# A change to a kernel

A Trainium2 kernel in raw Bass. Each change is traced through the code before it is run; then its result is given, and at the end why.

## The inputs

From the reference program:

~~~python
D_MODEL = 1024
BATCH = 1
SEQ = 512
DEPTH = 2
HEAD_DIM = 64
A_HEADS = 8
B_HEADS = 4
DILATED_CONFIGS = ((128, 1), (512, 4), (2048, 16))
MAX_WINDOW = 2048
Q_BLOCK = 128
A_WIDTH = A_HEADS * HEAD_DIM
B_QK_WIDTH = B_HEADS * 2 * HEAD_DIM
B_V_WIDTH = B_HEADS * 2 * HEAD_DIM
ATTN_IN = 3 * A_WIDTH + 2 * B_QK_WIDTH + B_V_WIDTH
ATTN_OUT = A_WIDTH + B_V_WIDTH
ATTN_SPLITS = (A_WIDTH, 2 * A_WIDTH, 3 * A_WIDTH, 3 * A_WIDTH + B_QK_WIDTH, 3 * A_WIDTH + 2 * B_QK_WIDTH)
LRU_WIDTH = D_MODEL
LRU_BLOCKS = 8
LRU_BLOCK_WIDTH = LRU_WIDTH // LRU_BLOCKS
LRU_C = 8.0
REC_CONV = 4
FFN_DIM = 3 * D_MODEL
FFN_CONV = 3
N_EVEN = (DEPTH + 1) // 2
N_ODD = DEPTH // 2
NORM_EPS = 1e-6
NEG_INF = -1e30
CHUNK = 64
A_HEADS_2 = 4
A_W = A_HEADS_2 * HEAD_DIM
A_LEFT_CHUNKS = 8
A_MAX_REL = 128
B_Q_LORA = 256
B_KV_LORA = 128
B_NOPE = 64
B_ROPE = 32
B_V = 64
ROPE_THETA = 10000.0
C_HEADS = 4
C_W = C_HEADS * HEAD_DIM
FORGET_BIAS_MEAN = 3.0
CONV_CH = 256
CONV_K = 31
N_BRANCH = 4
def setup_inputs(seed=0):
    out = dict(first_inputs(seed))
    for name, value in second_inputs(seed + 1).items():
        if name != "x":
            out[name + "_2"] = value
    return out
def setup_inputs(seed=0):
    import zlib
    import numpy as np
    out = dict(_drawn_inputs(seed))
    spreads = {}
    factors = {'a_q_norm': 8.0,
     'a_k_norm': 8.0,
     'b_q_norm': 3.624,
     'b_k_norm': 3.981,
     'b_sub_norm': 3.399,
     'b_lam_q1': 8.0,
     'rec_norm': 4.439,
     'rec_gate_a_b': 8.0,
     'rec_gate_x_b': 8.0,
     'ffn_conv_b': 4.51,
     'b_gate_2': 8.0,
     'rel_bias_2': 5.346,
     'g_q_lat_2': 8.0,
     'g_kv_lat_2': 8.0,
     'b_dw_2': 4.952,
     'g_conv_ln_2': 9.099,
     'b_conv_ln_2': 26.928,
     'b_forget_2': 34.472,
     'g_ffn_2': 2.755}
    for name, (base, spread) in spreads.items():
        noise = np.random.default_rng([zlib.crc32(name.encode()), seed]).standard_normal(out[name].shape)
        drawn = base * np.exp(spread * noise) if base else spread * noise
        out[name] = __import__('jax').numpy.asarray(drawn.astype(out[name].dtype))
    for name, factor in factors.items():
        out[name] = (out[name] * factor).astype(out[name].dtype)
    return out
~~~

## The kernel

This version passes the check below. Parts that the changes do not touch are left out, as marked.

~~~python
import math
from contextlib import ExitStack
import numpy as np
import concourse.bass as bass
from concourse import mybir
F32 = mybir.dt.float32
F32R = mybir.dt.float32r
I32 = mybir.dt.int32
ALU = mybir.AluOpType
ACT = mybir.ActivationFunctionType
P = 128
S = 512
# ... lines 13 to 15 left out
NRAW = 3
WIDE = 6
NETWORK = ((0, 8), (8, 16), (16, 24))
MIXED = (((0, 8), (8, 16), (16, 24), (24, 32)), ((0, 8), (8, 16), (16, 32)))
NPAIR = 3
# ... lines 21 to 27 stand in the diff
class Signal:
    def __init__(self, sem):
        self.sem, self.n, self.at = sem, 0, {}
    def tick(self, *events, by=1):
        self.n += by
        for event in events:
            self.at[event] = self.n
        return self.sem, by
class Blank:
    def then_inc(self, sem, by):
        pass
    def wait_ge(self, sem, value):
        pass
# ... lines 41 to 47 left out
    def wait_ge(self, signal, event=None):
        value = signal.n if event is None else signal.at[event] if self.counted else signal.at.get(event, 0)
        if self.seen.get(signal, 0) < value:
            self.seen[signal] = value
            self.on.wait_ge(signal.sem, value)
# ... lines 53 to 94 left out
def program(nc, x_in, small_in, fixed_in, heads_in, rel_in, pos_in, out):
    lay, nsmall = small_layout()
    ctx = ExitStack()
    with ctx:
# ... lines 99 to 112 left out
        hid = sb("hid", [P, 32, S], F32R)
# ... lines 114 to 120 left out
        tmp = sb("tmp", [P, 10, S])
        rp = sb("rp", [P, S])
        rt = sb("rt", [P, S])
# ... lines 124 to 129 left out
        banks = [ctx.enter_context(nc.psum_tensor(f"ps{i}", [P, S], F32)) for i in range(8)]
# ... lines 131 to 145 left out
        sp8, s1, s2, s3, s4 = (spb[:, i, :] for i in range(5))
# ... lines 147 to 158 left out
        product = signal("product")
# ... lines 160 to 162 left out
        high = signal("high")
# ... lines 164 to 167 left out
        low = signal("low")
        summed = signal("summed")
        inverse = signal("inverse")
        scaled = signal("scaled")
# ... lines 172 to 175 left out
        taps = signal("taps")
        vec = signal("vec")
# ... lines 178 to 208 left out
        def whole(w):
            kind, i = sources[w]
# ... lines 211 to 227 left out
        def put_group(key, name, layer, c0, k0):
# ... lines 229 to 245 left out
            freed[n21] = [(added, (key, "s3"))]
            freed[n22] = [(added, (key, "s1")), (w_low, place[key, "a22"])]
            freed[n12] = [(w_low, place[key, "a12"]), (added, (key, "s4"))]
        hid_flat = hid[:].rearrange("p a b -> p (a b)")
# ... lines 250 to 256 left out
            return hid_flat[:, at + 2048:at + 2816], hid_flat[:, at + 2816:at + 3584]
        def plain_hidden(k):
            return hi_lo(hid, k - 1 if k else 15)
        def network_banks(c):
# ... lines 261 to 266 stand in the diff
                steps += [("up", i, c) for c in range(c0 + (i > 0), c1)]
                if i + 1 < len(parts):
                    steps.append(("up", i + 1, c1))
                steps.append(("down", i, None))
            return steps
        extra = tmp[:, 0:2, :].rearrange("p a b -> p (a b)")[:, 0:768]
        def mat(name, layer, c0, kn=8, segs=None, lead=()):
            return [(name, (layer,) + lead, P * k, segs or [(c0, c0 + P)]) for k in range(kn)]
# ... lines 275 to 277 left out
        for c in range(8):
            y["first", c] = (hid[:, 8 * (c // 4) + c % 4, :], hid[:, 8 * (c // 4) + 4 + c % 4, :])
        for layer in range(2):
            for c, pair in enumerate([(hid[:, 0, :], hid[:, 2, :]), (hid[:, 1, :], hid[:, 3, :]), hi_lo(hid, 12),
# ... lines 282 to 284 left out
        def attention_steps(stage, units, beside, behind=None):
# ... lines 286 to 341 left out
        after = unit_steps(3)
# ... lines 343 to 345 left out
        for p, n, after in ((3, 3, unit_steps(4)), (4, 6, unit_steps(5)), (5, 10, vb_steps(0))):
# ... lines 347 to 354 left out
        after = unit_steps(7)
# ... lines 356 to 423 left out
        def tensor(T):
# ... lines 425 to 576 left out
            def qk(p, i, j):
                kind, half = pairs[p]
# ... lines 579 to 656 left out
            def group_of_products(key, name, layer, c0, k0, inner, places):
                if (key, "a11") not in place:
                    put_group(key, name, layer, c0, k0)
                kind, L = key[0], key[1]
                for m in PRODUCTS:
                    w, q = place[key, m], OPERAND[m]
                    T.wait_ge(w_low, w)
                    for p in range(2):
# ... lines 665 to 668 left out
                        elif m == "a12":
                            T.wait_ge(resid, (key, "a11", p))
                        elif m == "s3":
                            T.wait_ge(resid, (key, "s2", p))
                        elif m == "s4":
                            T.wait_ge(resid, (key, "s1", p))
                        else:
                            T.wait_ge(resid, (key, "s3", p))
                        for i in range(4):
                            c = inner + 2 * i
                            if q < 2:
                                T.wait_ge(low, ("hid_a", kind, L, c))
                            elif q < 4:
                                T.wait_ge(low, ("hid_b", kind, L, c + 1))
                            else:
                                T.wait_ge(low, ("hid_e", kind, L, c + 1))
# ... lines 685 to 693 left out
                        last.then_inc(*product.tick((key, m, p), *([("slab", w)] if p else [])))
# ... lines 695 to 707 left out
            def network(L, m):
                at_slab["ring"], at_slab["since"] = WIDE, len(raw_slot)
                at_slab["guard"] = [] if L else [(turned, ("first", 31, 0))]
                for what, part, c in in_turn(NETWORK):
                    if what == "up":
                        for half in range(2):
                            bank = (2 * c + half) % 6
# ... lines 715 to 721 stand in the diff
                        for g in range(2):
                            group_of_products(("down", L, part, g), "ffn_w_down", L, 512 * g, 8 * part, 8 * part,
                                              network_banks(8 * part + 8))
                    else:
                        for o in range(8):
                            bank = (0, 1, 2, 3)[o % 4]
                            linear(bank, ("down", L, 2, o), mat("ffn_w_down", L, P * o, 24)[16:24],
                                   [plain_hidden(k) for k in range(8)], lambda k: T.wait_ge(low, ("hid", L, 16 + k)))
                            free[bank] = (resid, ("down", L, 2, o))
                at_slab["ring"] = NRAW
            network(0, 1)
            def rec_x(c):
                bank = 2 * (c % 2) + 1
                linear(bank, ("rec_x", c), mat("rec_w_in", 0, 1024 + P * c), xr, x_chunk(2))
                free[bank] = (taps, ("rec", c))
# ... lines 737 to 740 left out
            def rec_1(c):
                pair = hi_lo(hid, 8 + c % 2)
                for bank, name, gate in ((4, "rec_a", "rec_gate_a_w"), (5, "rec_i", "rec_gate_x_w")):
                    linear(bank, (name, c), [(gate, (0, c), 0, [(0, P)])], [pair], lambda k: T.wait_ge(low, ("rec_x", c)))
                free[4], free[5] = (act, ("rec_a", c)), (vec, ("rec_g", c))
            def y_rec(k):
                if k < 6:
                    T.wait_ge(pool, ("rec_y", k))
                else:
                    T.wait_ge(low, ("rec_y", k))
# ... lines 751 to 772 left out
            def hybrid(L):
# ... lines 774 to 777 left out
                def plain(key, c0=0, segs=None):
# ... lines 779 to 784 left out
                def gated(n, c):
# ... lines 786 to 788 left out
                    linear(b2, ("proj", L, n, c), [("w_branch_2", (L, n), P * k, [(P * c, P * c + P)]) for k in range(2)],
                           [y[L, 2 * n], y[L, 2 * n + 1]], lambda k: T.wait_ge(low, ("y", L, 2 * n + k)))
# ... lines 791 to 795 left out
                for what, a in steps2:
# ... lines 797 to 801 left out
                    elif what == "latent_norms":
                        for which, lhs in enumerate((mean256, mean128)):
                            bk = next_bank(("latent_norm", L, which))
                            T.wait_ge(low, ("latent", L, which))
# ... lines 806 to 811 left out
                    elif what == "b_key":
# ... lines 813 to 816 left out
                        linear(bk, ("b_key", L, a), [("w_ukv_2", (L,), 0, [(128 * h, 128 * h + 64) for h in (2 * a, 2 * a + 1)])],
                               lat[2:3], lambda k: T.wait_ge(low, ("lat", L, 2)))
                        free[bk] = (vec, ("b_key", L, a))
                    elif what == "b_query":
                        q0 = 96 * a
                        bk = next_bank(("b_query", L, a))
                        linear(bk, ("b_query", L, a), [("w_uq_2", (L,), P * k, [(q0, q0 + 96), (q0 + 80, q0 + 96),
                                                                              (q0 + 64, q0 + 80)]) for k in range(2)],
                               lat[0:2], lambda k: T.wait_ge(low, ("lat", L, k)))
                        free[bk] = (vec, ("b_query", L, a))
                    elif what == "b_values":
# ... lines 828 to 834 left out
                        for half in range(2):
# ... lines 836 to 846 left out
                            t.then_inc(*product.tick(*done))
# ... lines 848 to 852 left out
                    elif what == "conv_mean":
                        T.wait_ge(low, ("conv_sum", L))
# ... lines 855 to 857 left out
                    elif what == "conv_var":
                        T.wait_ge(low, ("conv_square", L))
# ... lines 860 to 866 left out
                    elif what == "score":
                        u, c = a // NB, a // NB % 2
                        lanes = []
                        for k in range(2):
                            o = 64 * k
                            if u < 2:
                                if a % NB == 0:
                                    T.wait_ge(scaled, ("c_head", L, c))
                                    T.wait_ge(scaled, ("c_head", L, 2 + c))
# ... lines 876 to 884 left out
                            else:
                                p0 = 64 * k + 32 * c
                                if a % NB == 0:
                                    T.wait_ge(scaled, ("c_head", L, 4 + c))
                                    T.wait_ge(scaled, ("c_head", L, 6 + c))
# ... lines 890 to 907 left out
                for o in range(8):
                    bank = (0, 1, 2, 3)[o % 4]
                    linear(bank, ("w_o", L, o), mat("w_o_2", L, P * o), [(hid[:, k, :], hid[:, 16 + k, :]) for k in range(8)],
                           lambda k: T.wait_ge(low, ("merged", L, k)))
                    free[bank] = (resid, ("w_o", L, o))
                at_slab["ring"], at_slab["since"] = WIDE, len(raw_slot)
                at_slab["guard"] = [(turned, (L, 23, 0)), (turned, (L, 23, 1))]
                for what, part, c in in_turn(MIXED[L]):
                    c0, c1 = MIXED[L][part]
# ... lines 917 to 923 stand in the diff
                        for g in range(2):
                            group_of_products(("down2", L, part, g), "w_down_2", L, 512 * g, c0, c0, mixed_banks(c1))
                    else:
                        for o in range(8 - L):
                            bank = (0, 1, 2, 3)[o % 4]
                            linear(bank, ("down2", L, part, o), mat("w_down_2", L, P * o, 32)[c0:c1],
                                   [plain_hidden(k) for k in range(c1 - c0)],
                                   lambda k: T.wait_ge(low, ("hid2", L, c0 + k)))
                            free[bank] = (resid, ("down2", L, part, o))
# ... lines 933 to 935 left out
            def last_product(half, between):
# ... lines 937 to 939 left out
                for k in range(16):
# ... lines 941 to 949 left out
                    T.wait_ge(low, ("hid2", 1, 16 + k))
# ... lines 951 to 956 left out
                last.then_inc(*product.tick(group + (half,)))
# ... lines 958 to 989 left out
        def scalar(A):
            ac = A.on
            high_done = {"n": 0}
            def slab_high(n):
                kind, i = sources[n]
# ... lines 995 to 998 left out
                if n >= NPAIR:
                    A.wait_ge(product, ("slab", n - NPAIR))
# ... lines 1001 to 1070 left out
            def qk(p, i, j):
# ... lines 1072 to 1075 left out
                A.wait_ge(product, ("qk", p, i))
                if p:
                    A.wait_ge(summed, ("qk", p - 1, i))
                ac.activation(tmp[:, 4 + i, :], banks[pair_banks[p][i]][:], ACT.Square).then_inc(*squared.tick(("qk", p, i)))
# ... lines 1080 to 1082 left out
            def qk_turn(p):
                kind, half = pairs[p]
# ... lines 1085 to 1088 left out
            def values_out(group, event, bank0, dst):
                for b in (1, 3):
                    A.wait_ge(product, (group, "block", b))
# ... lines 1092 to 1107 left out
            for what, a in steps0:
# ... lines 1109 to 1114 left out
                elif what == "vb":
# ... lines 1116 to 1118 left out
                    if j:
                        A.wait_ge(product, ("vb", half, i))
# ... lines 1121 to 1126 left out
                elif what == "mix":
# ... lines 1128 to 1130 left out
                    else:
                        if a > 4:
                            A.wait_ge(mean, ("sub", a - 1))
                        ac.activation(tmp[:, 1, :], banks[4][:], ACT.Square).then_inc(*squared.tick(("sub", a)))
                elif what == "submean":
                    A.wait_ge(mean, ("sub", a))
                    if a > 4:
                        A.wait_ge(low, ("y", "first", a - 1))
# ... lines 1139 to 1147 left out
                if o:
                    square_chunk(1, o - 1)
            square_chunk(1, 7)
            def pair_high(kind, L, c, b):
                if c % 2 == 0:
                    A.wait_ge(vec, ("t1", kind, L, c))
                    take_high(hidden(c, "a")[0], b, ("hid_a", kind, L, c))
                else:
                    A.wait_ge(vec, ("t2", kind, L, c))
                    take_high(hidden(c, "b")[0], b, ("hid_b", kind, L, c))
                    A.wait_ge(vec, ("t4", kind, L, c))
                    take_high(hidden(c, "e")[0], extra, ("hid_e", kind, L, c))
            def group_weights(key, between):
                for f in PRODUCTS:
                    weights((key, f))
                    if f in between:
                        between[f]()
            def softplus():
                A.wait_ge(vec, "softplus_in")
                ac.activation(s2, s2, ACT.Exp, scale=-1.0).then_inc(*act.tick("softplus"))
            def network(L, m):
# ... lines 1169 to 1175 stand in the diff
                        A.wait_ge(vec, ("hid", L, c))
                        take_high(plain_hidden(c - 16)[0], g, ("hid", L, c))
                behind = None
                for what, part, c in in_turn(NETWORK):
                    if what == "up":
                        ahead = part > 0 and c == NETWORK[part][0]
                        for half in range(2):
                            ch, j = c + 24 * half, 2 * c + half
                            weights(("up", L, c, half))
                            if c == 0 and half == 0:
                                root(m)
# ... lines 1187 to 1198 stand in the diff
                                *act.tick(("up", L, c, half)))
                            if half == 0 and behind is not None:
                                if behind > 8:
                                    A.wait_ge(product, (("down", L, (behind - 1) // 8 - 1, 1), "a22", 1))
# ... lines 1203 to 1209 stand in the diff
                        if (L, c) == (0, 11):
                            softplus()
                        if (L, c) == (1, 13):
                            A.wait_ge(vec, "angles")
# ... lines 1214 to 1220 stand in the diff
                        for o in range(8):
                            weights(("down", L, 2, o))
                            if o:
                                square_chunk(m + 1, o - 1)
                        square_chunk(m + 1, 7)
            network(0, 1)
            def rec_gate(c):
                A.wait_ge(scaled, ("rec_g", c))
                ac.activation(att[:, c, :], banks[2 * (c % 2)][:], ACT.Gelu_apprx_tanh).then_inc(*act.tick(("rec_g", c)))
            def rec_in(c):
                A.wait_ge(scaled, ("rec_x", c))
                ac.activation(att[:, 8 + c, :], banks[2 * (c % 2) + 1][:], ACT.Identity, bias=col("rec_conv_b", c),
                              scale=col("rec_conv_w", 4 * c + 3)).then_inc(*act.tick(("rec_x", c)))
            def rec_high(c):
                A.wait_ge(taps, ("rec", c))
# ... lines 1236 to 1238 left out
            def rec_1(c):
                e = ring(c)[0]
                A.wait_ge(product, ("rec_a", c))
# ... lines 1242 to 1244 left out
                A.wait_ge(product, ("rec_i", c))
# ... lines 1246 to 1252 left out
            def rec_exp(c):
                e = ring(c)[0]
                A.wait_ge(act, ("rec_t", c))
                ac.activation(e, e, ACT.Exp, bias=s1[:, c:c + 1], scale=s1[:, c:c + 1]).then_inc(*act.tick(("rec_e", c)))
# ... lines 1257 to 1341 left out
            def hybrid(L):
# ... lines 1343 to 1355 left out
                for what, a in steps2:
# ... lines 1357 to 1359 left out
                    elif what == "latent":
                        weights(("latent", L, a))
                        A.wait_ge(scaled, ("latent", L, a))
                        ac.activation(att[:, 11 + a, :], att[:, 8 + a, :], ACT.Square).then_inc(*squared.tick(("latent", L, a)))
# ... lines 1364 to 1385 left out
                    elif what == "b_key":
                        weights(("b_key", L, a))
                        A.wait_ge(product, ("b_key", L, a))
                        copy(att[0:64, 13 + 2 * a, :], banks[bank_of["b_key", L, a]][64:128, :], ("b_key", L, a))
                    elif what == "b_values":
                        weights(("b_values", L))
                        A.wait_ge(product, ("b_values", L, 1))
                        copy(att[:, 21, :], banks[bank_of["b_values", L, 1]][:], ("b_values", L, 1))
                    elif what == "b_query":
                        weights(("b_query", L, a))
                        A.wait_ge(product, ("b_query", L, a))
                        copy(att[0:64, 8 + a, :], banks[bank_of["b_query", L, a]][0:64, :], ("b_query", L, a))
                    elif what == "d_input":
                        c, half = a
                        weights(("d", L, c, half))
                        if half:
                            A.wait_ge(scaled, ("d", L, c))
# ... lines 1403 to 1413 left out
                    elif what == "conv_square":
                        for c in range(2):
                            A.wait_ge(vec, ("centred", L, c))
                            ac.activation(tmp[:, 1 + c, :], dcon[:, c, :], ACT.Square).then_inc(*squared.tick(("conv", L, c)))
# ... lines 1418 to 1449 left out
                for c in range(8):
                    gated(3, c)
                    A.wait_ge(vec, ("gated_sum", L, 3, c))
                    take_high(hid[:, c, :], att[:, 8 + c, :], ("merged", L, c))
                m = 5 + 2 * L
                for o in range(8):
                    weights(("w_o", L, o))
                    if o:
                        square_chunk(m, o - 1)
# ... lines 1459 to 1465 stand in the diff
                        A.wait_ge(act, ("up2", L, c))
                        take_high(plain_hidden(c - plain)[0], b, ("hid2", L, c))
                behind = None
                for what, part, c in in_turn(MIXED[L]):
                    c0, c1 = MIXED[L][part]
                    if what == "up":
                        ahead = part > 0 and c == c0
                        weights(("up2", L, c))
                        if c == 0:
# ... lines 1475 to 1490 stand in the diff
                        behind = None
                    else:
                        for o in range(8):
                            weights(("down2", L, part, o))
# ... lines 1495 to 1500 left out
            for half in range(2):
# ... lines 1502 to 1504 left out
                ac.activation(tmp[:, 2, cols], hT[:, 7, cols], ACT.Square).then_inc(*squared.tick(("last", half)))
# ... lines 1506 to 1513 left out
        def vector(V):
# ... lines 1515 to 1517 left out
            def take_low(pair, src, event):
                V.wait_ge(high, event)
                ve.tensor_tensor(pair[1], src, pair[0].bitcast(F32), ALU.subtract).then_inc(*low.tick(event))
            def chunk(m, c):
                gname, g0 = gains[m]
                hi, lo = xr[c]
                if gname:
                    V.wait_ge(high, ("x", m, c))
                    ve.scalar_tensor_tensor(out=lo, in0=hT[:, c, :], scalar=col(gname, g0 + c), in1=hi.bitcast(F32),
                                            op0=ALU.mult, op1=ALU.subtract).then_inc(*low.tick(("x", m, c)))
# ... lines 1528 to 1544 left out
            def residuals(at, group, m, name=None):
                for o in range(8):
                    event = (name or group) + (o,)
                    V.wait_ge(product, group + (o,))
# ... lines 1549 to 1558 left out
            def slab_sums(upto):
                while sums_done["n"] < min(upto, len(sources)):
# ... lines 1561 to 1570 left out
                    if f in ("s2", "s4"):
                        V.wait_ge(added, (key, "s1" if f == "s2" else "s2"))
# ... lines 1573 to 1576 left out
            def pair_difference(kind, L, c, b):
                first, second = slice(0, 256), slice(256, 512)
                ve.tensor_tensor(b[:, second], b[:, first], b[:, second], ALU.subtract).then_inc(*vec.tick(("t1", kind, L, c)))
            def pair_sums(kind, L, c, b, other):
                first, second, t2 = slice(0, 256), slice(256, 512), extra[:, 0:256]
                ve.scalar_tensor_tensor(out=t2, in0=other[:, second], scalar=-1.0, in1=b[:, second], op0=ALU.mult,
                                        op1=ALU.subtract).then_inc(*vec.tick(("t2", kind, L, c)))
                V.wait_ge(vec, ("t2", kind, L, c))
                ve.scalar_tensor_tensor(out=extra[:, 256:512], in0=t2, scalar=-1.0, in1=other[:, first], op0=ALU.mult,
                                        op1=ALU.subtract).then_inc(*vec.tick(("t3", kind, L, c)))
                ve.scalar_tensor_tensor(out=extra[:, 512:768], in0=t2, scalar=-1.0, in1=b[:, first], op0=ALU.mult,
                                        op1=ALU.subtract).then_inc(*vec.tick(("t4", kind, L, c)))
# ... lines 1589 to 1596 left out
            def group_sums(key, places, between):
                first, second = slice(0, 256), slice(256, 512)
                g = key[3]
                def onto(o, cols, bank, op, *events):
                    V.wait_ge(resid, last_sum[o])
                    wide = cols == slice(0, S)
                    dst = hT[:, o, cols].rearrange("p (a b) -> p a b", b=256) if wide else hT[:, o, cols]
                    src = banks[bank][:, 0:256].unsqueeze(1).to_broadcast([P, 2, 256]) if wide else banks[bank][:, 0:256]
                    ve.tensor_tensor(dst, dst, src, op).then_inc(*resid.tick(*events))
                    last_sum[o] = events[0]
                for f in PRODUCTS:
                    for p in range(2):
                        o1, o2, bank = 4 * g + 2 * p, 4 * g + 2 * p + 1, places[2 * REGION[f] + p]
                        V.wait_ge(product, (key, f, p))
                        if f == "a11":
                            onto(o2, slice(0, S), bank, ALU.subtract, (key, "a11x", p))
                            onto(o1, second, bank, ALU.add, (key, "a11", p))
                        elif f == "s1":
                            onto(o2, second, bank, ALU.subtract, (key, f, p))
                        elif f == "s2":
                            onto(o1, second, bank, ALU.add, (key, f, p))
                        elif f == "a12":
                            onto(o1, first, bank, ALU.add, (key, f, p))
                        elif f == "s3":
                            onto(o2, second, bank, ALU.subtract, (key, f, p))
                        elif f == "s4":
                            onto(o1, second, bank, ALU.add, (key, f, p))
                        else:
                            onto(o2, first, bank, ALU.subtract, (key, f, p))
                    sums_for((key, f))
                    if f in between:
                        between[f]()
# ... lines 1629 to 1748 left out
            def qk_turn(p):
                kind, half = pairs[p]
# ... lines 1751 to 1821 left out
            def softplus():
# ... lines 1823 to 1826 left out
                ve.tensor_tensor(s2, apar, s1, ALU.max).then_inc(*vec.tick("softplus_in"))
# ... lines 1828 to 1837 left out
            def angles():
# ... lines 1839 to 1851 left out
                c1 = 6.28125
                c2 = float(np.float32(2 * math.pi - c1))
                c2 = float(np.frombuffer((np.frombuffer(np.float32(c2).tobytes(), np.uint32) & 0xFFFFF000).tobytes(), np.float32)[0])
                c3 = 2 * math.pi - c1 - c2
                for cc in (c1, c2, c3):
# ... lines 1857 to 1860 left out
                V.wait_ge(step)
                ve.tensor_scalar(ang, ang, -3.1415925, None, ALU.max).then_inc(*vec.tick("angles"))
            def network(L, m):
                wc = lay["ffn_conv_w"][0] + 144 * L
# ... lines 1865 to 1873 stand in the diff
                        take_low(plain_hidden(c - 16), g, ("hid", L, c))
                behind = None
                for what, part, c in in_turn(NETWORK):
                    if what == "up":
                        for half in range(2):
# ... lines 1879 to 1881 left out
                            scale(j % 6, ("up", L, c, half), m, ("up", L, c, half))
                            if half == 0 and behind is not None:
                                combine(behind)
                            b, ps = tmp[:, 4 + j % 6, :], banks[j % 6]
                            V.wait_ge(act, ("up", L, c, half))
# ... lines 1887 to 1890 left out
                            ve.scalar_tensor_tensor(
                                out=b[:, 2:S], in0=ps[:, 0:S - 2], scalar=small[:, wc + 3 * ch:wc + 3 * ch + 1],
                                in1=b[:, 2:S], op0=ALU.mult, op1=ALU.add).then_inc(*taps.tick(("up", L, c, half)))
                            if half == 0:
# ... lines 1895 to 1910 stand in the diff
                        if (L, c) == (0, 11):
                            softplus()
                        if (L, c) == (1, 11):
                            angles()
# ... lines 1915 to 1928 stand in the diff
                        residuals((0, 1, 2, 3) * 2, ("down", L, 2), m + 1)
            network(0, 1)
            def rec_taps(c):
                xc, ps = att[:, 8 + c, :], banks[2 * (c % 2) + 1]
# ... lines 1933 to 1937 left out
                ve.scalar_tensor_tensor(out=xc[:, 3:S], in0=ps[:, 0:S - 3], scalar=col("rec_conv_w", 4 * c),
                                        in1=xc[:, 3:S], op0=ALU.mult, op1=ALU.add).then_inc(*taps.tick(("rec", c)))
            def rec_low(c):
                if c >= 2:
                    V.wait_ge(product, ("rec_i", c - 2))
# ... lines 1943 to 1945 left out
            def rec_1(c):
                V.wait_ge(act, ("rec_i", c))
                V.wait_ge(taps, ("rec", c))
# ... lines 1949 to 2002 left out
            def hybrid(L):
                m = 4 + 2 * L
                def c_head(n):
                    V.wait_ge(product, ("c_head", L, n))
                    V.wait_ge(inverse, ("root", m))
                    ve.scalar_tensor_tensor(out=att[:, n, :], in0=banks[bank_of["c_head", L, n]][:],
                                            scalar=-0.125 if n % 4 < 2 else 1.0, in1=rt[:], op0=ALU.mult,
                                            op1=ALU.mult).then_inc(*scaled.tick(("c_head", L, n)))
# ... lines 2011 to 2017 left out
                def gated(n, c):
# ... lines 2019 to 2021 left out
                    V.wait_ge(product, ("proj", L, n, c))
# ... lines 2023 to 2035 left out
                for what, a in steps2:
# ... lines 2037 to 2100 left out
                    elif what == "conv_sum":
                        V.wait_ge(taps, ("conv", L, 0, 30))
# ... lines 2103 to 2153 left out
                    elif what == "tap":
                        c, n = a
                        w = col("w_dw", 62 * L + 31 * c + 30 - n)
                        if n == 0:
                            V.wait_ge(vec, ("u", L, c))
                            V.wait_ge(product, ("b_values", L, 1))
                            ve.tensor_scalar(dcon[:, c, :], uu[:, c, :], w, col("b_dw", 2 * L + c), ALU.mult, ALU.add).then_inc(
                                *taps.tick(("conv", L, c, 0)))
                        elif c == 0:
                            V.wait_ge(taps, ("conv", L, 0, n - 1))
                            ve.scalar_tensor_tensor(out=dcon[:, 0, n:S], in0=uu[:, 0, 0:S - n], scalar=w, in1=dcon[:, 0, n:S],
                                                    op0=ALU.mult, op1=ALU.add).then_inc(*taps.tick(("conv", L, 0, n)))
# ... lines 2166 to 2187 left out
                for c in range(8):
                    gated(3, c)
                    take_low((hid[:, c, :], hid[:, 16 + c, :]), att[:, 8 + c, :], ("merged", L, c))
                m = 5 + 2 * L
                residuals((0, 1, 2, 3) * 2, ("w_o", L), m)
                plain = MIXED[L][-1][0]
# ... lines 2194 to 2202 stand in the diff
                        V.wait_ge(act, ("up2", L, c))
                        take_low(plain_hidden(c - plain), b, ("hid2", L, c))
                behind = None
                for what, part, c in in_turn(MIXED[L]):
                    c0, c1 = MIXED[L][part]
# ... lines 2208 to 2236 stand in the diff
                        residuals((0, 1, 2, 3) * 2, ("down2", L, part), m + 1)
                    else:
                        last_residuals()
            for L in range(2):
                hybrid(L)
            for half in range(2):
                cols = slice(256 * half, 256 * half + 256)
                V.wait_ge(product, ("down2", 1, 2, 7, half))
# ... lines 2245 to 2261 left out
        def gpsimd(G):
# ... lines 2263 to 2282 left out
            def rec_4(c):
                q = tmp[:, 4 + c % 4, :]
                G.wait_ge(high, ("rec_y", c))
                gp.tensor_tensor(hid[:, 8 + c, :], q, hid[:, c, :].bitcast(F32), ALU.subtract).then_inc(
# ... lines 2287 to 2460 left out
        for engine in (tensor, scalar, vector, gpsimd, sync):
# ... lines 2462 to 2532 left out
~~~

## The check

Each version is built for the chip and then run in the instruction-level simulator with its race detector on. The run must end, and the outputs must be finite and agree with the reference within bounds. A version can fail by a data race, a semaphore race, a deadlock, NaN or inf, wrong values, a read of memory that it has not written, or a refusal by the build. The simulator fills memory that was never written with NaN and refuses most reads of bytes that still belong to an earlier tile.

## Change 1, to the kernel above

~~~diff
--- before.py
+++ after.py
@@ -21,7 +21,7 @@
 LAG = 2
 EPS = 1e-6
 BIG = 1e30
-PRODUCTS = ("a11", "s1", "a12", "s2", "s4", "s3", "a22")
+PRODUCTS = ("a11", "s1", "s2", "a12", "s3", "s4", "a22")
 REGION = {"a11": 0, "s1": 1, "s2": 2, "a12": 0, "s3": 2, "s4": 1, "a22": 2}
 OPERAND = {"a11": 0, "s1": 1, "a12": 2, "s4": 3, "s2": 4, "s3": 5, "a22": 6}
 LOG1P = [2.0 / (2 * i + 1) for i in range(9)]
@@ -261,6 +261,10 @@
             return [(2 * c + i) % 6 for i in (2, 3, 4, 5, 0, 1)]
         def mixed_banks(c):
             return [(c + i) % 6 for i in (1, 2, 3, 4, 0, 5)]
+        def network_chunk(c):
+            return tmp[:, 4 + 2 * c % 6, :] if c <= 16 and c % 2 == 0 else banks[2 * c % 6][:]
+        def mixed_chunk(L, c):
+            return tmp[:, 4 + c % 6, :] if c <= MIXED[L][-1][0] and c % 2 == 0 else banks[c % 6][:]
         def in_turn(parts):
             steps = []
             for i, (c0, c1) in enumerate(parts):
@@ -715,7 +719,14 @@
                             first = c == 0 and half == 0
                             linear(bank, ("up", L, c, half), mat("ffn_w_up", L, P * (c + 24 * half)), xr, x_chunk(m),
                                    between=square_sum if first and m == 1 else None)
-                            free[bank] = (taps, ("up", L, c, half))
+                            if half:
+                                free[bank] = (taps, ("up", L, c, half))
+                            elif c > 16:
+                                free[bank] = (low, ("hid", L, c))
+                            elif c % 2:
+                                free[bank] = (low, ("hid_b", "down", L, c))
+                            else:
+                                free[bank] = (vec, ("hid", L, c))
                             if first and m != 1:
                                 root(m)
                     elif part < 2:
@@ -917,7 +928,13 @@
                     if what == "up":
                         bank = c % 6
                         linear(bank, ("up2", L, c), mat("w_up_2", L, P * c), xr, x_chunk(5 + 2 * L))
-                        free[bank] = (scaled, ("up2", L, c))
+                        plain = MIXED[L][-1][0]
+                        if c > plain:
+                            free[bank] = (low, ("hid2", L, c))
+                        elif c % 2:
+                            free[bank] = (low, ("hid_b", "down2", L, c))
+                        else:
+                            free[bank] = (act, ("up2", L, c))
                         if c == 0:
                             root(5 + 2 * L)
                     elif c1 < 32:
@@ -1169,7 +1186,7 @@
                 bc = lay["ffn_conv_b"][0] + 48 * L
                 wc = lay["ffn_conv_w"][0] + 144 * L
                 def split(c):
-                    g = tmp[:, 4 + 2 * c % 6, :]
+                    g = network_chunk(c)
                     if c < 16:
                         pair_high("down", L, c, g)
                     else:
@@ -1187,12 +1204,12 @@
                             if ahead and half:
                                 weights((("down", L, part - 1, 0), "a11"))
                             A.wait_ge(scaled, ("up", L, c, half))
-                            if c >= 19:
-                                A.wait_ge(low, ("hid", L, c - 3))
-                            elif c >= 3 and c % 2:
+                            if c == 19:
+                                A.wait_ge(low, ("hid", L, 16))
+                            elif c >= 3 and c % 2 and c < 19:
                                 A.wait_ge(vec, ("t3", "down", L, c - 2))
                             elif c >= 3:
-                                A.wait_ge(low, ("hid_b", "down", L, c - 3))
+                                A.wait_ge(vec, ("hid", L, c - 3))
                             ac.activation(tmp[:, 4 + j % 6, :], banks[j % 6][:], ACT.Identity,
                                           bias=small[:, bc + ch:bc + ch + 1],
                                           scale=small[:, wc + 3 * ch + 2:wc + 3 * ch + 3]).then_inc(
@@ -1203,7 +1220,7 @@
                                 split(behind)
                         g = tmp[:, 4 + 2 * c % 6, :]
                         A.wait_ge(taps, ("up", L, c, 0))
-                        ac.activation(g, g, ACT.Gelu_apprx_tanh).then_inc(*act.tick(("gelu", L, c)))
+                        ac.activation(banks[2 * c % 6][:], g, ACT.Gelu_apprx_tanh).then_inc(*act.tick(("gelu", L, c)))
                         behind = c
                         if c == 23:
                             split(23)
@@ -1214,7 +1231,7 @@
                             ac.activation(rp[64:128, :], tmp[64:128, 2, :], ACT.Sin).then_inc(*act.tick("rope"))
                     elif part < 2:
                         c = 8 * part + 8
-                        group_weights(("down", L, part, 0), {"a12": lambda: split(c)})
+                        group_weights(("down", L, part, 0), {"s2": lambda: split(c)})
                         group_weights(("down", L, part, 1), {})
                         behind = None
                     else:
@@ -1459,7 +1476,7 @@
                 square_chunk(m, 7)
                 plain = MIXED[L][-1][0]
                 def split2(c):
-                    b = tmp[:, 4 + c % 6, :]
+                    b = mixed_chunk(L, c)
                     if c < plain:
                         pair_high("down2", L, c, b)
                     else:
@@ -1475,16 +1492,18 @@
                             root(m)
                         if ahead:
                             weights((("down2", L, part - 1, 0), "a11"))
-                        b = tmp[:, 4 + c % 6, :]
                         A.wait_ge(scaled, ("up2", L, c))
-                        ac.activation(b, b, ACT.Square).then_inc(*act.tick(("up2", L, c)))
+                        if c >= 6 and c % 2 == 0 and c <= plain:
+                            A.wait_ge(vec, ("t3", "down2", L, c - 5))
+                        ac.activation(mixed_chunk(L, c), banks[c % 6][:], ACT.Square).then_inc(*act.tick(("up2", L, c)))
+                        if part and c == c0 + 2:
+                            A.wait_ge(product, (("down2", L, part - 1, 1), "a22", 1))
                         if behind is not None:
-                            if behind > 8:
-                                A.wait_ge(product, (("down2", L, min((behind - 1) // 8, plain // 8) - 1, 1), "a22", 1))
                             split2(behind)
                         behind = c
-                        if c == 31:
-                            split2(31)
+                        if c == 31 or (c == c1 - 1 and c1 < 32):
+                            split2(c)
+                            behind = None
                     elif c1 < 32:
                         group_weights(("down2", L, part, 0), {"s1": lambda: split2(c1)})
                         group_weights(("down2", L, part, 1), {})
@@ -1865,9 +1884,9 @@
                 def combine(c):
                     if c < 16 and c % 2:
                         V.wait_ge(vec, ("hid", L, c))
-                        pair_sums("down", L, c, tmp[:, 4 + 2 * c % 6, :], tmp[:, 4 + 2 * (c - 1) % 6, :])
+                        pair_sums("down", L, c, network_chunk(c), network_chunk(c - 1))
                 def split(c):
-                    g = tmp[:, 4 + 2 * c % 6, :]
+                    g = network_chunk(c)
                     if c < 16:
                         pair_low("down", L, c, g)
                     else:
@@ -1895,16 +1914,16 @@
                                 if behind is not None:
                                     split(behind)
                                 sums_for(("up", L, c, 0), 3)
-                        g, v = tmp[:, 4 + 2 * c % 6, :], tmp[:, 4 + (2 * c + 1) % 6, :]
+                        g, v = banks[2 * c % 6][:], tmp[:, 4 + (2 * c + 1) % 6, :]
                         behind = c
                         if c in (8, 16):
                             continue
                         V.wait_ge(act, ("gelu", L, c))
                         V.wait_ge(taps, ("up", L, c, 1))
-                        ve.tensor_tensor(g, g, v, ALU.mult).then_inc(*vec.tick(("hid", L, c)))
+                        ve.tensor_tensor(network_chunk(c), g, v, ALU.mult).then_inc(*vec.tick(("hid", L, c)))
                         if c < 16 and c % 2 == 0:
                             V.wait_ge(vec, ("hid", L, c))
-                            pair_difference("down", L, c, g)
+                            pair_difference("down", L, c, network_chunk(c))
                         if c == 23:
                             split(23)
                         sums_for(("up", L, c, 1), 4)
@@ -1915,14 +1934,14 @@
                     elif part < 2:
                         c = 8 * part + 8
                         def finish():
-                            g, v = tmp[:, 4 + 2 * c % 6, :], tmp[:, 4 + (2 * c + 1) % 6, :]
+                            g, v = network_chunk(c), tmp[:, 4 + (2 * c + 1) % 6, :]
                             V.wait_ge(act, ("gelu", L, c))
                             V.wait_ge(taps, ("up", L, c, 1))
-                            ve.tensor_tensor(g, g, v, ALU.mult).then_inc(*vec.tick(("hid", L, c)))
+                            ve.tensor_tensor(g, banks[2 * c % 6][:], v, ALU.mult).then_inc(*vec.tick(("hid", L, c)))
                             if c < 16:
                                 V.wait_ge(vec, ("hid", L, c))
-                                pair_difference("down", L, c, g)
-                        group_sums(("down", L, part, 0), network_banks(c), {"a11": finish, "a12": lambda: split(c)})
+                                pair_difference("down", L, c, network_chunk(c))
+                        group_sums(("down", L, part, 0), network_banks(c), {"a11": finish, "s2": lambda: split(c)})
                         group_sums(("down", L, part, 1), network_banks(c), {})
                         behind = None
                     else:
@@ -2194,9 +2213,9 @@
                 def combine2(c):
                     if c < plain and c % 2:
                         V.wait_ge(act, ("up2", L, c))
-                        pair_sums("down2", L, c, tmp[:, 4 + c % 6, :], tmp[:, 4 + (c - 1) % 6, :])
+                        pair_sums("down2", L, c, mixed_chunk(L, c), mixed_chunk(L, c - 1))
                 def split2(c):
-                    b = tmp[:, 4 + c % 6, :]
+                    b = mixed_chunk(L, c)
                     if c < plain:
                         pair_low("down2", L, c, b)
                     else:
@@ -2208,29 +2227,30 @@
                     if what == "up":
                         if c == 0:
                             root(m)
-                        b = tmp[:, 4 + c % 6, :]
                         V.wait_ge(product, ("up2", L, c))
                         V.wait_ge(inverse, ("root", m))
-                        if c >= plain + 6:
-                            V.wait_ge(low, ("hid2", L, c - 6))
-                        elif c >= 6:
-                            V.wait_ge(low, ("hid_e", "down2", L, (c - 6) | 1))
-                        ve.scalar_tensor_tensor(out=b, in0=banks[c % 6][:], scalar=0.0, in1=rt[:], op0=ALU.max,
+                        ve.scalar_tensor_tensor(out=banks[c % 6][:], in0=banks[c % 6][:], scalar=0.0, in1=rt[:], op0=ALU.max,
                                                 op1=ALU.mult).then_inc(*scaled.tick(("up2", L, c)))
                         if behind is not None:
                             combine2(behind)
-                        if c < plain and c % 2 == 0:
+                        if c < plain and c % 2 == 0 and not (part and c == c0):
                             V.wait_ge(act, ("up2", L, c))
-                            pair_difference("down2", L, c, b)
+                            pair_difference("down2", L, c, mixed_chunk(L, c))
                         if behind is not None:
                             split2(behind)
                         behind = c
-                        if c == 31:
-                            split2(31)
+                        if c == 31 or (c == c1 - 1 and c1 < 32):
+                            combine2(c)
+                            split2(c)
+                            behind = None
                         if not (part and c == c0):
                             sums_for(("up2", L, c), 4)
                     elif c1 < 32:
-                        group_sums(("down2", L, part, 0), mixed_banks(c1), {"a12": lambda: split2(c1)})
+                        def finish2():
+                            if c1 < plain:
+                                V.wait_ge(act, ("up2", L, c1))
+                                pair_difference("down2", L, c1, mixed_chunk(L, c1))
+                        group_sums(("down2", L, part, 0), mixed_banks(c1), {"a11": finish2, "s2": lambda: split2(c1)})
                         group_sums(("down2", L, part, 1), mixed_banks(c1), {})
                         behind = None
                     elif L == 0:
~~~

### Trace

1. The hunks.
- PRODUCTS becomes a11, s1, s2, a12, s3, s4, a22; REGION is unchanged.
- `network_chunk`, `mixed_chunk`: a tmp row for even c up to 16 or `plain`, else a PSUM bank.
- Tensor `network`: `free[bank]` for half 0 moves to `low` or `vec` events.
- Tensor `hybrid`: `free[bank]` for up2 moves to `low` or `act` events.
- Scalar `network`: `split` reads `network_chunk`; waits before Identity change; Gelu writes `banks[2*c%6]`; `split(c)` hangs on "s2".
- Scalar `hybrid`: Square reads the bank and writes `mixed_chunk`; new "t3" wait; "a22" wait moved; `split2(c)` added at `c1-1`.
- Vector `network`: the gate product reads the bank; `finish` likewise; split on "s2".
- Vector `hybrid`: relu-scale in place in the bank; `low` waits removed; `finish2` added; split at `c1-1`.

2. Product order. The printed chain: a12 waits resid "a11" (both region 0), s3 waits "s2" (region 2), s4 waits "s1" (region 1), a22 waits "s3" (region 2). In the new order every predecessor comes earlier, so no cycle forms. The waits of a11, s1 and s2 are left out.

3. Operand legality. Gelu writes fp32 to PSUM from ScalarE, which is legal. For odd c the gate product has output and `in0` in the bank and `v` in SBUF: one PSUM input. `pair_sums` runs for odd c: `b` is a bank, `other` (even) is tmp, `t2` is `extra` in SBUF. t2 reads other and b, t3 reads t2 and other, t4 reads t2 and b: at most one PSUM input each. `pair_difference` reads `b` twice, but only for even c below 16 or `plain`, where the chunk is tmp. The Trainium skill, "PSUM — Partial Sum Buffer", limits VectorE to one PSUM tensor input; every new instruction keeps to it. `pair_low` is left out.

4. Network banks. c=0: bank 0, gelu into bank 0 after `taps(0,0)`, product into tmp row 4, freed by `vec("hid")`. c=1: bank 2; V writes in place, t2 and t4 read it; A's hid_b `take_high` waits only on t2. Can A read bank 2 while V's t4 reads it? The printed wait allows that overlap in time, and the same page counts two engines reading one bank as a collision. `take_high` is left out, so this stays possible, not shown.

5. Network tmp waits. c=3 writes rows 4+6%6=4 and 5, last used by c=0. It waits t3 of c=1, the last printed read of row 4. V ran `split(0)` during c=1, before `combine(1)` during c=2. A issues `split(1)` at c=2 and waits t4, so t3 is already ticked. c=4 writes rows 6, 7 and waits `hid(1)`, which reads row 7; closed. c=19 waits `low hid 16`, the last reader of row 6; c=20 waits `hid 17`. No cycle appears.

6. Group banks, network. For c=8 the chunk bank is 16%6=4; `network_banks(8)` gives 0,1,2,3,4,5, so region 2 is banks 4, 5. s2 now comes third and writes bank 4, freed by `vec("hid",8)`, ticked in `finish` after the a11 sums. That comes before V's wait on s2, so there is no deadlock, provided the left-out lines use `free`. Chunk 8 lives in tmp, so `split(8)` after s2 reads intact data.

7. Mixed steps, L=0, plain=24. `in_turn` gives up 0..7, up 8, down 0, up 9..15, up 16, down 1, up 17..23, up 24, down 2, up 25..31, down 3. At c=7 both engines split 6, then 7, and set behind=None. At c=8 nothing is split; `mixed_banks(8)` gives 3,4,5,0,2,1, and bank 2 is freed by `act("up2",8)`. The tmp guard: c=6 writes row 4 after t3 of c=1; c=8 writes row 6 after t3 of 3; c=24 writes row 4 after t3 of 19. Each names the last reader of that row.

8. Hooks. The scalar side keeps `{"s1": lambda: split2(c1)}`; the vector difference moved into `finish2` after the a11 sums. A waits t1 of c1 after `weights(s1)`; V needs only product a11 and `act("up2",c1)`. V takes the low part after the s2 sums, and A's high came earlier. This closes. Whether writing `hidden(8,"a")` in the middle of group 0 is safe depends on `hidden`, which is left out; the hook keys show that place was used for it before the change.

9. The moved "a22" wait. The old line ran before `split2(behind)` for every behind>8: at behind=9 it waited for group 1 of part 0. The new line is `if part and c == c0 + 2`. For part 1, c0=8, it fires at c=10, just before `split2(9)`. At c=9 behind is None. Part 2 fires at c=18 before `split2(17)`; part 3 at c=26 before `split2(25)`. L=1 has c0=8 and 16, firing at 10 and 18. The old wait for behind=16 or 24 never ran there, since behind was reset. The guard is equivalent. Besides, `scaled("up2",9)` follows product up2 9, and the Trainium skill, "TensorE: Matmul & The Clock Gate", states that matmuls complete in program order.

10. In-place Square. For odd c, or c>plain, A reads and writes bank c%6 after `scaled`; V reads it after `act("up2")` in `combine2` or `split2`. V's relu write to the bank follows `product`, which follows `free`. The removed `low` waits guarded tmp rows that V no longer writes first. For c=25..31 the bank is freed by `low("hid2",c)`; c=31 reuses bank 1 after c=25, split at c=26. For odd c the release is `low("hid_b")`; A's hid_e high reads `extra`, not the bank.

11. `extra` reuse at c=7. V's order: combine2(6) does nothing, split2(6), combine2(7) rewrites `extra`. The previous contents (c=5) were consumed by split2(5) at c=6 through `take_low`, which waits on `high` hid_e; A's read is therefore ordered. V's own low read of `extra` precedes t2, and before t2 V waits `act("up2",7)`, which follows `scaled("up2",7)`, ticked by a V instruction after that read; `pair_low` is left out. On A, split2(7) waits t2 of 7, which V reaches after `high` of hid_a 6; A issues that first. No cycle.

12. L=1, plain=16: chunk 16 is tmp row 8, split on the hooks into `plain_hidden(0)`; c=17..31 use banks; c1=32 gives a single `split2(31)`; `combine2(31)` is empty. The down products of o = 0..6 in the last part use banks 0..3, freed by `low hid2` of 30, 31, 26, 27, all ticked beforehand.

13. Weighing. No printed line gives a certain fault: PSUM operands are legal, the bank releases name the last reader, and the waits form no cycle. The riskiest new access is A's `take_high` of an odd chunk's bank beside V's t4 read (step 4); against the next matmul that bank is closed by `free[bank] = (low, ("hid_b", ...))`, and both accesses are reads, so a refusal is possible rather than certain. The forecast is a pass, with a bank conflict as the main alternative.

Verdict before the run: it passes the check (chance of passing: 57 in 100).

### Result

The version failed with a data race.

~~~text
PsumBankConflict: PSUM bank conflict (core 0): Activation READ(ps2) and the earlier DVE READ(ps2) both use PSUM bank 2, partitions 0-31, and nothing orders them: the earlier instruction is DVE instruction #441 and engine Activation is only synchronized with DVE instructions through #439.
Prior Instruction I-5724 : DVE TensorScalarPtr out=[dt.float32@tmp_set+512:[[5120, 128], [1, 256]]] in=[dt.float32@tmp_set:[[5120, 128], [1, 256]], -1, dt.float32@ps2_set:[[512, 128], [1, 256]]] op0=AluOpType.mult reverse0=False op1=AluOpType.subtract reverse1=False apply_transpose=False is_tensor_scalar_addr=False is_scalar_tensor_tensor=True is_tensor_tensor_scan=False negate_second_output=False  update:S[vec]++1
Current Instruction I-1595 : ACT Activation wait:S[vec]>=51 out=[dt.float32r@hid_set+1024:[[16384, 128], [1, 512]]] in=[dt.float32@ps2_set:[[512, 128], [1, 512]], 0, 1, 0] func=ActivationFunctionType.Copy  update:S[high]++1
~~~

## Trying a fix

Step 4 found it: ps2 is chunk 1's bank, DVE #441 is t4 in `pair_sums`, and the Activation is the hid_b `take_high`, synchronized only through #439, t2. `pair_high` must wait for t4 first; that one function serves both networks and every odd chunk.

~~~diff
--- before.py
+++ after.py
@@ -1171,7 +1171,6 @@
                     take_high(hidden(c, "a")[0], b, ("hid_a", kind, L, c))
                 else:
-                    A.wait_ge(vec, ("t2", kind, L, c))
+                    A.wait_ge(vec, ("t4", kind, L, c))
                     take_high(hidden(c, "b")[0], b, ("hid_b", kind, L, c))
-                    A.wait_ge(vec, ("t4", kind, L, c))
                     take_high(hidden(c, "e")[0], extra, ("hid_e", kind, L, c))
             def group_weights(key, between):
~~~

The t4 count covers t2 and t3, so ScalarE reads the bank after VectorE's last read in `pair_sums`; `take_low` already waits on `high`. Between t2 and t4 VectorE waits only on t2, so no cycle arises. The run stopped at chunk 1: the mixed networks and the `finish2` hook, where ScalarE now waits after `s1`, remain unproved and could hide a deadlock. A pass is more likely than not. Chance of passing: 77 in 100.

The patched version passed the check.

The pass confirms that waiting for t4 orders the two reads; the patched version was not run on a chip. It cures the fault and gives up only the hid_b copy's possible overlap with t3 and t4. "Every odd chunk" is too wide: `pair_high` takes chunks below 16 or `plain`. That VectorE's later reads of the bank go through `take_low` rests on `pair_low`, which is left out.

## Why change 1 failed

The Trainium skill, "PSUM — Partial Sum Buffer", forbids two engines on one bank and quadrant at once, reads included. Before the change `b` was a `tmp` row in SBUF, where both engines could read together. On a chip, overlapping ScalarE and VectorE reads would, by that page, end in status 1004 and mostly wrong read data (not run for this kernel).

The trace in hindsight. Step 4 named the exact pair, "Can A read bank 2 while V's t4 reads it?", then let it go: "`take_high` is left out, so this stays possible, not shown." It assumed that an unseen wait might order the copy. The printed `pair_high` spoke against that: `b` is passed as the source, and `A.wait_ge(vec, ("t4", kind, L, c))` stands after that call, which would be redundant if the call already waited for t4.

Step 13 is false in "both accesses are reads, so a refusal is possible rather than certain". The cited page counts reads against reads, and the check objects to missing order, not to timing. The line it cites, `free[bank] = (low, ("hid_b", ...))`, guards the next matmul, a different pair. Its opening, "No printed line gives a certain fault", is false too: the printed "t2" wait together with the new `network_chunk` leaves the two reads unordered.

Step 10 never tested the same pair for odd `mixed_chunk` banks below `plain`, which go through the same `pair_high`; the patched version's wait covers them too. The bank and row numbers in steps 5 to 7 and 12 recount correctly. Step 9 slips in "The old wait for behind=16 or 24 never ran there, since behind was reset": for L=1 the last part runs from 16 to 32, so the old line was reached with behind=24 at c=25. It only repeated the wait made at behind=17, so this has no bearing on the failure.

To carry over. When a change moves a buffer from SBUF into a PSUM bank, list every access to that bank by TensorE, ScalarE and VectorE, reads included, in unchanged helpers too, and check that waits order any two of them that are on different engines and touch the same 32-partition quadrant.
